# A change to a kernel

A Trainium2 kernel in raw Bass. Each change is traced through the code before it is run; then its result is given, and at the end why.

## The inputs

From the reference program:

~~~python
D_MODEL = 1024
BATCH = 1
SEQ = 256
DEPTH = 1
MEM_LEN = 256
NORM_EPS = 1e-6
A_GROUPS = ((128, 1), (512, 4), (2048, 16))
A_N_GROUPS = len(A_GROUPS)
A_HEADS = 4
A_HEAD_DIM = 128
A_WIDTH = A_HEADS * A_HEAD_DIM
BLOCK = 128
R_HEAD = 64
R_HEADS = 8
R_WIDTH = R_HEADS * R_HEAD
R_DECAY_LORA = 64
R_AAA_LORA = 64
R_GATE_LORA = 128
R_GN_EPS = 64e-5
C_HEADS = 4
C_HEAD_DIM = 128
C_WIDTH = C_HEADS * C_HEAD_DIM
ROPE_THETA = 500000.0
ROT_DIM = A_HEAD_DIM // 4
N_BRANCH = 3
BRANCH_WIDTH = 512
N_EXPERTS = 32
TOP_K = 4
D_FF = D_MODEL
SWIGLU_ALPHA = 1.702
SWIGLU_LIMIT = 7.0
MOE_ROWS = 256
A_QKV_COLS = A_N_GROUPS * A_WIDTH
R_COLS = 3 * R_WIDTH + R_DECAY_LORA + R_AAA_LORA + R_GATE_LORA
R_SPLITS = (R_WIDTH, 2 * R_WIDTH, 3 * R_WIDTH, 3 * R_WIDTH + R_DECAY_LORA,
            3 * R_WIDTH + R_DECAY_LORA + R_AAA_LORA)
GATE_COLS = N_BRANCH * D_MODEL
OFF_AQ = 0
OFF_AK = OFF_AQ + A_QKV_COLS
OFF_AV = OFF_AK + A_QKV_COLS
OFF_R = OFF_AV + A_QKV_COLS
~~~

The reference program's inputs, by name, type and shape:

~~~text
x: float32 [1, 256, 1024]
mem: float32 [1, 256, 1024]
positions: int32 [1, 256]
norm_mix: float32 [1, 1024]
w_in: float32 [1, 1024, 9984]
b_gate: float32 [1, 3072]
a_q_gain: float32 [1, 128]
a_k_gain: float32 [1, 128]
r_mu: float32 [1, 1792]
r_w0: float32 [1, 512]
r_w2: float32 [1, 64, 512]
r_a0: float32 [1, 512]
r_a2: float32 [1, 64, 512]
r_g2: float32 [1, 128, 512]
r_k_k: float32 [1, 512]
r_k_a: float32 [1, 512]
r_r_k: float32 [1, 8, 64]
r_ln_w: float32 [1, 512]
r_ln_b: float32 [1, 512]
mem_norm: float32 [1, 1024]
w_mem_kv: float32 [1, 1024, 1024]
c_q_gain: float32 [1, 128]
c_k_gain: float32 [1, 128]
w_branch: float32 [1, 3, 512, 1024]
w_out: float32 [1, 1024, 1024]
norm_ffn: float32 [1, 1024]
router_w: float32 [1, 1024, 32]
router_b: float32 [1, 32]
exp_w1: float32 [1, 32, 1024, 2048]
exp_b1: float32 [1, 32, 2048]
exp_w2: float32 [1, 32, 1024, 1024]
exp_b2: float32 [1, 32, 1024]
~~~

## The kernel

This version passes the check below. Parts that the changes do not touch are left out, as marked.

~~~python
import math
from contextlib import ExitStack
import concourse.bass as bass
from concourse import mybir
# ... lines 5 to 10 stand in the diff
P = 128
D = 1024
T = 256
NT = T // P
KC = D // P
W = 512
HEADS, HD = 4, 128
# ... lines 18 to 41 left out
OFF_CQ = OFF_R + R_COLS
OFF_GATE = OFF_CQ + W
# ... lines 44 to 53 left out
ORDER = [("vec", 0), ("normx", 0), ("rz", 0), ("angle", 0), ("rz", 1), ("rz", 2), ("rz", 3), ("normm", 0), ("kk_raw", 0), ("lora", 0),
# ... lines 55 to 58 left out
         ("av", 1), ("seq", 0), ("attn_s", 1), ("seq", 1), ("attn_t", 1), ("seq", 2), ("aq", 2), ("seq", 3), ("ak", 2),
         ("gn", 0), ("av", 2), ("gn2", 0), ("attn_s", 2), ("gates", (1, 0)), ("gates", (1, 1)), ("attn_t", 2),
         ("gates", (1, 2)), ("gates", (1, 3)), ("outA", 0), ("gates", (0, 0)), ("gates", (0, 1)), ("gates", (0, 2)),
# ... lines 62 to 77 stand in the diff
TURNS = GROUP * PIECES // SLOTS
QUADS = E // GROUP
def build(nc, A, out):
    ctx = ExitStack()
    with ctx:
        def sb(name, shape, dt=F32):
            return ctx.enter_context(nc.sbuf_tensor(name, shape, dt))
        sems = {}
        def S(name):
# ... lines 87 to 97 stand in the diff
        merged = sb("merged", [P, KC, T])
        EA = sb("EA", [P, 8, 1024])
        vecT = sb("vecT", [P, NROWS])
# ... lines 101 to 130 left out
            return rows[r0:r0 + n, :]
        def row_source(name):
# ... lines 133 to 139 stand in the diff
            return ap.rearrange("p (m t) -> p m t", t=CH)
        r_, k_, v_, bv = FA[:, 0, :], FA[:, 1, :], FA[:, 2, :], FA[:, 4, :]
        wag = FA[:, 3, 0:2 * T].rearrange("p (a t) -> p a t", t=T)
# ... lines 143 to 152 left out
        zq, zk = A1[:, 0, :].rearrange("p (t n) -> p t n", t=NT), A1[:, 1, :].rearrange("p (t n) -> p t n", t=NT)
        qT, kT = ch(A1[:, 2, :]), ch(A1[:, 3, :])
        vv, O = A1[:, 4, :].rearrange("p (t n) -> p t n", t=NT), A1[:, 5, :].rearrange("p (t n) -> p t n", t=NT)
# ... lines 156 to 171 stand in the diff
        def piece_no(g, j, s):
# ... lines 173 to 179 stand in the diff
        def products(eng, g, j, s):
            reached(eng, f"slot_used{piece_slot(j, s)}", piece_no(g, j, s) + 1)
        family = {"mT": "hT", "nT": "hT", "kt": "vt", "bt": "vt", "lak": "lab", "lrb": "lab", "lrk": "lab", "lw": "lora",
                  "la": "lora", "lg": "lora", "ck": "qk", "cq": "qk", "aq": "qk", "ak": "qk", "av": "cv", "ckT": "qkT",
                  "cqT": "qkT", "aqT": "qkT", "akT": "qkT", "bn": "gn", "gm": "gn", "gv": "gn"}
        ledger, by_kind, in_bank = {}, {}, []
        def Filled(kind):
            return S(f"{family.get(kind, kind)}_filled")
        def Drained(kind):
            return S(f"{family.get(kind, kind)}_drained")
        def filled(eng, kind, *idx):
            b, n = ledger[(kind, idx)]
            eng.wait_ge(Filled(kind), n)
            return banks[b]
        def drained(eng, kind, *idx):
            eng.wait_ge(Drained(kind), ledger[(kind, idx)][1])
# ... lines 196 to 198 left out
        def prob(g, t):
            if g < NG:
                nk = 128 * (t + 1)
# ... lines 202 to 207 left out
        def reached(eng, name, value):
            if not isinstance(value, int) or value > 0:
                eng.wait_ge(S(name), value)
# ... lines 211 to 224 left out
        xgT = EA[:, 3, 512:1024].rearrange("p (k c) -> p k c", c=CAP)
        glu, sig = EA[:, 4, 0:W], EA[:, 4, W:2 * W]
# ... lines 227 to 233 stand in the diff
        block = ctx.enter_context(nc.Block())
        @block.tensor
        def _(pe):
            mm = nc.tensor.matmul
            def claim(kind, *idx):
                b = len(in_bank) % 8
                if len(in_bank) >= 8:
                    drained(pe, in_bank[-8][0], *in_bank[-8][1])
                f = family.get(kind, kind)
                by_kind[f] = by_kind.get(f, 0) + 1
                ledger[(kind, idx)] = (b, by_kind[f])
                in_bank.append((kind, idx))
                return banks[b]
            def done(ins, kind):
                ins.then_inc(Filled(kind), 1)
            def vec(_):
                pe.wait_ge(S("ident_landed"), 16)
                pe.wait_ge(S("rows_landed"), 16 * len(ROWS))
                done(nc.tensor.transpose(claim("vec")[:, 0:NROWS], rows[0:NROWS, :], ident[0:NROWS, 0:NROWS]), "vec")
            def turn(kind, src, sem):
# ... lines 254 to 256 left out
            def turn_tile(kind, src, t):
                for half in range(2):
                    bank = claim(kind, t, half)
                    for j in range(4):
# ... lines 261 to 282 stand in the diff
                drained(pe, "rz", 13)
                for p in range(PAIRS):
                    for kind, lhs, rhs in (("lw", w2a[0:64, p * P:(p + 1) * P], wag[0:64, 0, :]),
# ... lines 286 to 297 stand in the diff
                        pe.wait_ge(S("rot_done"), srckind[1] * NT + t + 1)
                    else:
                        drained(pe, srckind[1], t)
                    bank = claim(kind, t)
                    for h in range(HEADS):
                        ins = nc.tensor.transpose(bank[:, h * P:(h + 1) * P], src[:, t, h * P:(h + 1) * P], ident)
                    done(ins, kind)
            def ck(_):
# ... lines 306 to 322 stand in the diff
            def kkn(_):
                pe.wait_ge(S("const_landed"), 16)
# ... lines 325 to 338 left out
            def tok(_):
# ... lines 340 to 347 left out
            def L(_):
# ... lines 349 to 368 left out
            def inv_b(l):
# ... lines 370 to 380 left out
            def seq(c):
# ... lines 382 to 423 left out
            def gn(_):
                for c in range(NCH):
                    drained(pe, "sY", c)
                for half in range(2):
                    done(mm(claim("gm", half)[:, :], cc("jblk"), yB[:, half * W:(half + 1) * W], start=True, stop=True), "gm")
            def gn2(_):
                pe.wait_ge(S("gnsq_ready"), 1)
# ... lines 431 to 443 stand in the diff
                        for t in range(NT):
                            pe.wait_ge(S("rot_done"), (g * 2 + i) * NT + t + 1)
                            bank = claim(kind, g, t)
# ... lines 447 to 462 left out
            def attn_t(g):
                for t, part, h0, nh, nk, k0 in tile_parts(g):
                    pr_, _ = prob(g, t)
                    pe.wait_ge(S("probs_ready"), NT * ORDER_ATTN.index(g) + t + 1)
# ... lines 467 to 473 left out
                for t in range(NT):
                    _, pt = prob(g, t)
                    parts = [p for p in tile_parts(g) if p[0] == t]
                    for p in parts:
                        drained(pe, "pT", g, t, p[1])
                    if g < NG:
                        for tt in range(NT):
                            drained(pe, "av", g, tt)
                    else:
                        for tt in range(NT):
                            drained(pe, "cv", tt)
# ... lines 485 to 493 left out
            def out_heads(n):
                for t in range(NT):
                    pe.wait_ge(S("o_ready"), NT * (n - 1) + t + 1)
                    bank = claim("oT", n, t)
                    for h in range(HEADS):
                        ins = nc.tensor.transpose(bank[:, h * P:(h + 1) * P], O[:, t, h * P:(h + 1) * P], ident)
# ... lines 500 to 510 stand in the diff
                        else:
# ... lines 512 to 523 stand in the diff
                                     start=(kc == 0), stop=(kc == KC - 1))
                        done(ins, "wo")
                        if t:
                            (turn_x, logits)[half](t - 1)
            def turn_x(t):
                for half in range(2):
                    drained(pe, "wo", t, half)
# ... lines 531 to 635 left out
        def _(dve):
# ... lines 637 to 640 left out
                ins.then_inc(S("dve_step"), 1)
                dve.wait_ge(S("dve_step"), steps[0])
# ... lines 643 to 648 stand in the diff
                drained(dve, "vec")
                link(ts(omm[:, :], vcol("r_mu", 0, 14), -1.0, 1.0, ALU.mult, ALU.add))
# ... lines 651 to 678 left out
            def scaled(name, src, dst, sem, i):
                dve.wait_ge(S("rstd_ready"), NORMS.index(name) + 1)
                for t in range(NT):
                    ts(dst[:, t, :], src[:, t, :], rst[:, i + t:i + t + 1], None, ALU.mult).then_inc(S(sem), 1)
            def turned(kind, gain, dst):
                for t in range(NT):
                    turned_tile(kind, gain, dst, t)
            def turned_tile(kind, gain, dst, t):
                for half in range(2):
                    ps = filled(dve, kind, t, half)
                    drain(tt(dst[:, 4 * half:4 * half + 4, t * P:(t + 1) * P],
                             ps[:, :].rearrange("p (a b) -> p a b", b=P),
# ... lines 691 to 704 stand in the diff
                    drain(stt(d, ps[:, 0:T - 1], vcol("r_mu", n), d, ALU.mult, ALU.add), "rz")
            def kk_raw(_):
                drained(dve, "rz", 13)
# ... lines 708 to 750 left out
            def ck(_):
# ... lines 752 to 754 left out
            def cq(_):
# ... lines 756 to 763 left out
            def attn_s(g):
                m_new, m_old = mx[:, g % 2, :, :], mx[:, (g + 1) % 2, :, :]
                n_at = ORDER_ATTN.index(g)
                for t in range(NT):
                    pr_, _ = prob(g, t)
                    parts = [p for p in tile_parts(g) if p[0] == t]
                    for _t, part, h0, nh, nk, k0 in parts:
# ... lines 771 to 777 left out
                        drained(dve, "sc", g, t, part)
# ... lines 779 to 785 left out
            def attn_t(g):
                n_at = ORDER_ATTN.index(g)
                for t in range(NT):
                    ps = filled(dve, "pv", g, t)
                    dve.wait_ge(S("probs_ready"), NT * n_at + t + 1)
                    if g in (0, NG):
                        if g == 0 and t == 0:
                            for tt_ in range(NT):
                                dve.wait_ge(S("oT_filled"), ledger[("oT", (1, tt_))][1])
# ... lines 795 to 806 left out
                        tt(o3, o3, each(mx[:, 3, t, :], HD), ALU.mult).then_inc(S("o_ready"), 1)
# ... lines 808 to 813 stand in the diff
                        tt(merged[:, c, :], ps[:, 0:T], sg[c % 2], ALU.mult).then_inc(S("pj_drained"), 1)
                    else:
                        tt(gp[c % 2], ps[:, 0:T], sg[c % 2], ALU.mult).then_inc(S("pj_drained"), 1)
                        dve.wait_ge(S("pj_drained"), ledger[("pj", (b, c))][1])
                        tt(merged[:, c, :], merged[:, c, :], gp[c % 2], ALU.add).then_inc(S("merged_ready"), 1)
            def L(_):
                for kind, dst, mask in (("lab", LabT, "strict"), ("lak", LakT, "strict"), ("lrb", LrbT, "incl"), ("lrk", LrkT, "incl")):
                    for half in range(2):
                        ps = filled(dve, kind, half)
                        s = slice(half * W, (half + 1) * W)
                        drain(tt(mm64(dst[:, s]), mm64(ps[:, :]), rep(cc(mask), 8), ALU.mult), kind)
# ... lines 825 to 833 left out
            def inv_b(l):
# ... lines 835 to 841 left out
            def seq(c):
# ... lines 843 to 863 left out
            def gn2(_):
# ... lines 865 to 875 left out
                dve.wait_ge(S("pj_filled"), ledger[("pj", (2, KC - 1))][1])
                tt(yT[:, :, :].rearrange("p a b -> p (a b)"), gnd, g_, ALU.mult).then_inc(S("yb_ready"), 1)
            def wo(_):
                for t in range(NT):
                    for half in range(2):
                        ps = filled(dve, "wo", t, half)
                        s = slice(half * W, (half + 1) * W)
                        drain(tt(x[:, t, s], x[:, t, s], ps[:, :], ALU.add), "wo")
# ... lines 884 to 887 left out
            def choose(t):
                dve.wait_ge(S("late_landed"), 16 * 5)
                dve.wait_ge(S("zero_ready"), 1)
                dve.wait_ge(S("rstd_ready"), NORMS.index(("ffn", t)) + 1)
# ... lines 892 to 905 left out
            stages = {"vec": vec, "normx": normx, "angle": angle, "normm": normm, "kk_raw": kk_raw, "rz": rz, "kk": kkn, "bonus": bonus, "tilde": tilde,
# ... lines 907 to 913 stand in the diff
                for t in range(NT):
# ... lines 915 to 917 left out
            for t in range(NT):
                dve.wait_ge(S("rstd_ready"), NORMS.index(("ffn", t)) + 1)
                drained(dve, "wo", t, 1)
                ts(xn[:, t, :], x[:, t, :], rst[:, 4 + t:5 + t], None, ALU.mult).then_inc(S("xn_ready"), 1)
# ... lines 922 to 1010 left out
        def _(act):
            a = nc.scalar
            def drain(ins, kind):
# ... lines 1014 to 1019 stand in the diff
            act.dma_start(posi[:, :], A["positions"].rearrange("o (t p) -> p (o t)", p=P), allow_slow_non_contiguous=True).then_inc(S("pos_landed"), 16)
            def squares(name, i, n, src, junk, wait=True):
                if NORMS.index(name):
                    act.wait_ge(S("squares_ready"), NORMS.index(name))
# ... lines 1024 to 1026 left out
            def vec(_):
                pass
            def normx(_):
                act.wait_ge(S("x_landed"), 16)
                squares("x", 0, NT, lambda t: x[:, t, :], lambda t: A1[:, 3 + t, :])
                act.dma_start(const[:, P:NCONST], A["consts"][:, P:NCONST]).then_inc(S("const_landed"), 16)
                for i, name in enumerate(("a_q_gain", "a_k_gain", "c_q_gain", "c_k_gain")):
                    act.dma_start(gains[:, i, :], A[name].to_broadcast([P, HD])).then_inc(S("gains_landed"), 16)
# ... lines 1035 to 1040 stand in the diff
                act.wait_ge(S("angle_ready"), 1)
                rs = A1[:, 5, 128:128 + NT * HALF].rearrange("p (t k) -> p t k", t=NT)
                rc = A1[:, 5, 192:192 + NT * HALF].rearrange("p (t k) -> p t k", t=NT)
# ... lines 1044 to 1046 left out
                a.activation(trig[:, :, ROT + HALF:2 * ROT], rs, ACT.Sin).then_inc(S("trig_ready"), 1)
            dst_rz = [ch(r_), ch(k_), ch(v_), wag]
# ... lines 1049 to 1056 stand in the diff
                drained(act, "rz", 13)
                a.activation(wag[0:64, 0, :], wag[0:64, 0, :], ACT.Tanh).then_inc(S("wlo_ready"), 1)
                a.activation(wag[:, 1, :], wag[:, 1, :], ACT.Sigmoid).then_inc(S("wlo_ready"), 1)
                for p in range(PAIRS):
                    ps = filled(act, "lw", p)
                    drain(a.activation(ch(sgw)[:, p, :], ps[:, 0:T], ACT.Sigmoid, bias=vcol("r_w0", p)), "lw")
                    ps = filled(act, "la", p)
                    drain(a.activation(ch(a_)[:, p, :], ps[:, 0:T], ACT.Sigmoid, bias=vcol("r_a0", p)), "la")
                    ps = filled(act, "lg", p)
                    drain(copy(ch(g_)[:, p, :], ps[:, 0:T]), "lg")
# ... lines 1067 to 1069 left out
            def ck(_):
# ... lines 1071 to 1076 left out
            def cv(_):
                for t in range(NT):
                    ps = filled(act, "cv", t)
                    drain(copy(vv[:, t, :], ps[:, :]), "cv")
            def evac_T(kind, idx, dst):
                t = idx[-1]
                ps = filled(act, kind, *idx)
                drain(copy(dst[:, :, t * P:(t + 1) * P], ps[:, :].rearrange("p (h k) -> p h k", k=P)), kind)
            def cq(_):
# ... lines 1086 to 1099 left out
            def attn_s(g):
# ... lines 1101 to 1114 left out
            def attn_t(g):
                for t, part, h0, nh, nk, k0 in tile_parts(g):
                    _, pt = prob(g, t)
                    ps = filled(act, "pT", g, t, part)
                    drain(copy(pt[:, h0:h0 + nh, :, :].rearrange("p h b k -> p (h b k)"), ps[:, 0:nh * nk]), "pT")
                if g == NG:
                    outs(1)
            def outs(n):
                for t in range(NT):
                    ps = filled(act, "oT", n, t)
                    if n == 2:
                        act.wait_ge(S("pj_filled"), ledger[("pj", (1, KC - 1))][1])
                    drain(copy(yT[:, :, t * P:(t + 1) * P], ps[:, :].rearrange("p (h k) -> p h k", k=P)), "oT")
            def gates(part):
# ... lines 1129 to 1134 stand in the diff
                    drain(a.activation(sg[c % 2], ps[:, 0:T], ACT.Sigmoid, bias=vcol("b_gate", 8 * b + c)), "gz")
            def tok(_):
                for kind, dst in (("vt", Vt), ("kt", Kt), ("bt", Bt)):
                    for half in range(2):
                        ps = filled(act, kind, half)
                        drain(copy(dst[:, half * W:(half + 1) * W], ps[:, :]), kind)
# ... lines 1141 to 1144 left out
            def av(g):
                for t in range(NT):
                    ps = filled(act, "av", g, t)
                    drain(copy(vv[:, t, :], ps[:, :]), "av")
            def inv(l):
                if l:
                    for half in range(2):
                        ps = filled(act, "iT", l, half)
                        drain(copy(Tm[:, half * W:(half + 1) * W], ps[:, :]), "iT")
            def gn2(_):
                drained(act, "gv", 1)
                a.activation(gnr, gnr, ACT.Sqrt).then_inc(S("gn_root"), 1)
# ... lines 1157 to 1163 stand in the diff
                for half in range(2):
                    drained(act, "wo", t, half)
# ... lines 1166 to 1169 left out
            def expert(g, j, n):
                k = GROUP * g + j
                for i, bank in enumerate((U0, U1)):
                    products(act, g, j, 2 * i + 1)
                    reached(act, "tu_filled", 2 * k)
                    copy(usb[:, i * W:(i + 1) * W], bank[:, :]).then_inc(S("u_evac"), 1)
# ... lines 1176 to 1179 left out
                copy(GTw, GB[:, 0:T]).then_inc(S("gt_evac"), 1)
                products(act, g, j, 5)
                copy(ysb, YB[:, :]).then_inc(S("y_evac"), 1)
            def serve(r):
                if isinstance(r, int):
                    act.wait_ge(S("gate_turned"), 1)
                    copy(GTw, GB[:, 0:T]).then_inc(S("gt_evac"), 1)
# ... lines 1187 to 1198 left out
        def _(pool):
# ... lines 1200 to 1210 left out
            def normx(_):
# ... lines 1212 to 1214 left out
            def ck(_):
                for t in range(NT):
                    root(8 + 4 * t, HEADS, HD)
            def cq(_):
# ... lines 1219 to 1265 left out
            def inv(l):
# ... lines 1267 to 1270 left out
                else:
                    pool.wait_ge(S("iT_filled"), ledger[("iT", (l, 1))][1])
# ... lines 1273 to 1287 left out
        def _(sp):
            sp.dma_start(x[:, :, :], A["x"].rearrange("o (t p) n -> p (o t) n", p=P)).then_inc(S("x_landed"), 16)
# ... lines 1290 to 1306 stand in the diff
                w2 = A["exp_w2"][0, bass.ds(e, 1), :, :].rearrange("o (k p) n -> p (o k) n", p=P)
# ... lines 1308 to 1327 stand in the diff
            sp.dma_start(b1raw.rearrange("p (q f) -> p q f", f=P),
# ... lines 1329 to 1339 stand in the diff
            def load_groups(r, first):
                with sp.Fori(first, QUADS) as g:
# ... lines 1342 to 1344 left out
            sp.wait_ge(S("flag_ready"), 1)
# ... lines 1346 to 1349 left out
            sp.wait_ge(S("all_added"), 1)
            sp.dma_start(out.rearrange("o (t p) n -> p (o t) n", p=P), x[:, :, :]).then_inc(S("out_written"), 16)
# ... lines 1352 to 1370 stand in the diff
    def put(name, val):
        a, n = CONST[name]
# ... lines 1373 to 1410 left out
~~~

## The check

Each version is built for the chip and then run in the instruction-level simulator with its race detector on. The run must end, and the outputs must be finite and agree with the reference within bounds. A version can fail by a data race, a semaphore race, a deadlock, NaN or inf, wrong values, a read of memory that it has not written, or a refusal by the build. The simulator fills memory that was never written with NaN and refuses most reads of bytes that still belong to an earlier tile. The race detector takes semaphore waits and drains, with what follows from them, as order. Queue order serves between TensorE's matmuls and transposes, except in the row-tile case below; on another engine it does not order a compute instruction's write after an earlier compute instruction's read, whatever the distance. It also counts as data races, when nothing orders them, two engines on one PSUM bank and 32-partition quadrant, reads included; two matmuls from different row tiles of one tiling mode into one bank and quadrant; and two Pool instructions in which different Q7 cores both read or both write the same 16 partitions, the cores being counted from each operand's start partition. A wait on an engine's compute instruction covers its earlier compute instructions. Most reads of SBUF or PSUM bytes last written under another tensor's name are refused, padding included.

## Change 1, to the kernel above

~~~diff
--- before.py
+++ after.py
@@ -5,6 +5,7 @@
 from concourse.alu_op_type import AluOpType as ALU
 import numpy as np
 F32 = mybir.dt.float32
+F32R = mybir.dt.float32r
 I32 = mybir.dt.int32
 ACT = mybir.ActivationFunctionType
 AX = mybir.AxisListType.X
@@ -62,16 +63,37 @@
          ("gates", (0, 3)), ("wo", 0)]
 NORMS = ["x", "mem"] + [("ck", t) for t in range(NT)] + [("cq", t) for t in range(NT)] + \
     [(k, g, t) for g in range(NG) for k in "qk" for t in range(NT)] + [("ffn", t) for t in range(NT)]
+def quarters(stage, arg):
+    return {"rz": 4 if arg != 3 else 2, "cq": 4, "aq": 4, "ak": 4, "av": 4, "gates": 2}.get(stage, 0)
 def weight_loads():
-    out = [("r", i) for i in range(4)] + [("mk", 0), ("mv", 0), ("cq", 0)]
-    for st, a in ORDER:
-        if st in ("aq", "ak", "av"):
-            out += [(st, a)]
+    lasts = {"ck": 5, "cv": 5, "gates": 3.3, "L": 4.5, "tok": 3, "attn_s": 3, "attn_t": 3, "inv_a": 1, "inv_b": 2, "seq": 2}
+    out, free, held, now, q, after = {}, [0.0] * RAW, [-1] * RAW, 0.0, 0, -1
+    for i, (st, a) in enumerate(ORDER):
+        names = {"rz": [("r", a, h) for h in range(2 if a != 3 else 1)], "ck": [("mk", 0, 0), ("mk", 0, 1)],
+                 "cv": [("mv", 0, 0), ("mv", 0, 1)]}.get(st, [])
+        if st in ("cq", "aq", "ak", "av"):
+            names = [(st, a, 0), (st, a, 1)]
         if st == "gates":
-            b, part = a
-            out += {0: [("g0", b), ("wb", b)], 2: [("g1", b)]}.get(part, [])
-    return out + [("wo", 0), ("wo", 1)]
-RING = 4
+            names = [("g", a[0], a[1])] + ([("wb", a[0], a[1] // 2)] if a[1] % 2 == 0 else [])
+        takes = lasts.get(st, quarters(st, a))
+        for n, name in enumerate(names):
+            slot = free.index(min(free))
+            after, held[slot] = max(after, held[slot]), -1
+            if name[0] in PLAIN:
+                out[name] = (None, slot, after)
+                held[slot] = ORDER.index((st, (a[0], a[1] + 1))) if st == "gates" else i
+                free[slot] = now + takes * (2 if st == "gates" else 1)
+            else:
+                out[name] = (q, slot, after)
+                free[slot] = now + 2 * n - 2
+                q += 2
+        now += takes
+    return out
+PLAIN = ("mk", "mv", "wb")
+RAW = 3
+QUARTERS = 4
+FIRST_QUARTER = {o: sum(quarters(*p) for p in ORDER[:i]) for i, o in enumerate(ORDER)}
+NQ = sum(quarters(*o) for o in ORDER)
 PIECES = 6
 SLOTS = 8
 GROUP = 4
@@ -87,11 +109,19 @@
             if name not in sems:
                 sems[name] = ctx.enter_context(nc.semaphore(name))
             return sems[name]
+        with ExitStack() as until_experts:
+            def part(name, shape):
+                return until_experts.enter_context(nc.sbuf_tensor(name, shape, F32R))
+            w_hi, w_lo = part("w_hi", [P, QUARTERS, 1024]), part("w_lo", [P, QUARTERS, 1024])
+            until_experts.enter_context(nc.sbuf_tensor("raw_slot_0", [P, 2048], F32))
+            h_lo = part("h_lo", [P, KC, T])
         ring = sb("ring", [P, PIECES, 4096])
+        with ExitStack() as until_experts:
+            h_hi = part("h_hi", [P, KC, T])
+        xn = sb("xn", [P, NT, D])
         const = sb("const", [P, NCONST])
         gains = sb("gains", [P, 4, HD])
         x = sb("x", [P, NT, D])
-        hT = sb("hT", [P, KC, T])
         A1 = sb("A1", [P, 6, 1024])
         PY = sb("PY", [P, 4096])
         PP, yT = PY[:, 0:3072], PY[:, 3072:4096].rearrange("p (h t) -> p h t", t=T)
@@ -133,7 +163,7 @@
             if name == "r_r_k":
                 return A[name].rearrange("o (a c) b -> (o a) (c b)", c=2)
             return A[name].rearrange("o (a b) -> (o a) b", b=P)
-        FA = ring[:, RING:PIECES, :].rearrange("p a (b c) -> p (a b) c", c=1024)
+        FA = ring[:, 4:PIECES, :].rearrange("p a (b c) -> p (a b) c", c=1024)
         def ch(ap):
             return ap.rearrange("p (a t) -> p a t", t=T)
         def mm64(ap):
@@ -156,16 +186,37 @@
         hx = PP[:, 0:2048].rearrange("p (t n) -> p t n", t=NT)
         memx = A1[:, 0:2, :]
         rows = A1[:, 2, 0:P]
-        memT = merged
+        memT, h32 = merged, merged
         sg = [A1[:, 0, 0:T], A1[:, 0, T:2 * T]]
         gp = [A1[:, 1, 0:T], A1[:, 1, T:2 * T]]
         loads = weight_loads()
-        load_no = {n: i for i, n in enumerate(loads)}
-        base = [sum(1 for i in range(len(loads)) if i % RING == s) if s < RING else 0 for s in range(SLOTS)]
-        def weights(eng, name):
-            i = load_no[name]
-            eng.wait_ge(S(f"slot_landed{i % RING}"), 16 * (i // RING + 1))
-            return ring[:, i % RING, :]
+        raw_slots = [ring[:, 2, 0:2048], ring[:, 3, 0:2048], ring[:, 3, 2048:4096]]
+        wo_slots = [A1[:, 2:6, :].rearrange("p a b -> p (a b)"), ring[:, 3, :]]
+        raw_no, in_slot = {}, [0] * RAW
+        for name, (q, slot, _) in loads.items():
+            in_slot[slot] += 1
+            raw_no[name] = in_slot[slot]
+        quarter_of = {q + i: (name, i) for name, (q, slot, _) in loads.items() if q is not None for i in range(2)}
+        def raw(eng, name):
+            slot = loads[name][1]
+            eng.wait_ge(S(f"raw_landed{slot}"), 16 * raw_no[name])
+            return raw_slots[slot]
+        def raw_quarter(eng, q):
+            name, i = quarter_of[q]
+            w = raw(eng, name)
+            if name[0] in ("r", "g"):
+                return w.rearrange("p (k n) -> p k n", n=256)[:, :, i * P:(i + 1) * P]
+            return w[:, i * 1024:(i + 1) * 1024].rearrange("p (k n) -> p k n", n=W)
+        def to_split(done, upto, stage):
+            while done[0] < min(upto, NQ) and loads[quarter_of[done[0]][0]][2] < stage:
+                yield done[0]
+                done[0] += 1
+        def part_quarter(parts, q):
+            name, i = quarter_of[q]
+            return parts[:, q % QUARTERS, :].rearrange("p (k n) -> p k n", n=P if name[0] in ("r", "g") else W)
+        quarter_done = {}
+        def quarter_used(eng, q):
+            eng.wait_ge(*quarter_done[q])
         slots = [ring[:, s, :] for s in range(PIECES)] + [A1[:, 2:6, :].rearrange("p a b -> p (a b)"), PY[:, :]]
         def piece_slot(j, s):
             return (PIECES * j + s) % SLOTS
@@ -173,7 +224,7 @@
             return TURNS * g + (PIECES * j + s) // SLOTS
         def piece(eng, g, j, s):
             i = piece_slot(j, s)
-            eng.wait_ge(S(f"slot_landed{i}"), 16 * base[i] + 16 * piece_no(g, j, s) + 16)
+            eng.wait_ge(S(f"slot_landed{i}"), 16 * piece_no(g, j, s) + 16)
             return slots[i]
         def piece_used(ins, j, s):
             ins.then_inc(S(f"slot_used{piece_slot(j, s)}"), 1)
@@ -227,7 +278,6 @@
         lin, actT = EA[:, 5, 0:W], EA[:, 5, W:2 * W]
         ysb = EA[:, 6, 0:W]
         usb = A1[:, 0, :]
-        xn = hT[:, :, :].rearrange("p a b -> p (a b)").rearrange("p (t n) -> p t n", t=NT)
         hnT = A1[:, 0:2, :].rearrange("p a (b t) -> p (a b) t", t=T)
         XG, U0, U1, TU, YB, C0, C1, GB = banks
         LO, HI = slice(0, CAP), slice(CAP, 2 * CAP)
@@ -261,22 +311,42 @@
                         c = 4 * half + j
                         ins = nc.tensor.transpose(bank[:, j * P:(j + 1) * P], src[:, t, c * P:(c + 1) * P], ident)
                     done(ins, kind)
-            def channel_chunk(bank, w, c, rhs, nk=KC, width=W):
-                for kc in range(nk):
-                    ins = mm(bank[:, 0:T], w[:, kc * width + c * P:kc * width + (c + 1) * P], rhs[:, kc, :],
-                             start=(kc == 0), stop=(kc == nk - 1))
-                return ins
+            def channel_quarter(kind, idx, q):
+                bank = claim(kind, *idx)
+                pe.wait_ge(S("w_lo_ready"), q + 1)
+                hi, lo = part_quarter(w_hi, q), part_quarter(w_lo, q)
+                for kc in range(KC):
+                    mm(bank[:, 0:T], hi[:, kc, :], h_hi[:, kc, :], start=(kc == 0), stop=False)
+                    mm(bank[:, 0:T], hi[:, kc, :], h_lo[:, kc, :], start=False, stop=False)
+                    ins = mm(bank[:, 0:T], lo[:, kc, :], h_hi[:, kc, :], start=False, stop=(kc == KC - 1))
+                done(ins, kind)
+                quarter_done[q] = (Filled(kind), ledger[(kind, tuple(idx))][1])
+            def token_quarters(kind, idx, q0):
+                tiles = [claim(kind, *idx, t) for t in range(NT)]
+                for q in range(q0, q0 + 4):
+                    pe.wait_ge(S("w_lo_ready"), q + 1)
+                    hi, lo = part_quarter(w_hi, q), part_quarter(w_lo, q)
+                    for t, bank in enumerate(tiles):
+                        for k in range(2):
+                            kc, ts_ = 2 * (q - q0) + k, slice(t * P, (t + 1) * P)
+                            mm(bank[:, :], h_hi[:, kc, ts_], hi[:, k, :], start=(kc == 0), stop=False)
+                            mm(bank[:, :], h_hi[:, kc, ts_], lo[:, k, :], start=False, stop=False)
+                            ins = mm(bank[:, :], h_lo[:, kc, ts_], hi[:, k, :], start=False, stop=(kc == KC - 1))
+                        if q == q0 + 3:
+                            done(ins, kind)
+                    if q < q0 + 3:
+                        quarters_used[0] += 1
+                        ins.then_inc(S("quarter_used"), 1)
+                        quarter_done[q] = (S("quarter_used"), quarters_used[0])
+                    else:
+                        quarter_done[q] = (Filled(kind), ledger[(kind, (*idx, NT - 1))][1])
+            quarters_used = [0]
             def rz(i):
                 if i == 0:
-                    for t in range(NT):
-                        for half in range(2):
-                            drained(pe, "hT", t, half)
-                w = weights(pe, ("r", i))
-                width = W if i < 3 else 256
-                for c in range(width // P):
-                    bank = claim("rz", 4 * i + c)
-                    ins = channel_chunk(bank, w, c, hT, width=width)
-                    done(ins, "rz")
+                    pe.wait_ge(S("h_lo_ready"), 4)
+                q = FIRST_QUARTER[("rz", i)]
+                for c in range(quarters("rz", i)):
+                    channel_quarter("rz", (4 * i + c,), q + c)
             def lora(_):
                 pe.wait_ge(S("lora_landed"), 48)
                 pe.wait_ge(S("wlo_ready"), 2)
@@ -286,12 +356,17 @@
                                            ("la", w2a[64:128, p * P:(p + 1) * P], wag[64:128, 0, :]),
                                            ("lg", g2w[:, p * P:(p + 1) * P], wag[:, 1, :])):
                         done(mm(claim(kind, p)[:, 0:T], lhs, rhs, start=True, stop=True), kind)
-            def token_tile(kind, t, src, w):
-                bank = claim(kind, t)
-                for kc in range(KC):
-                    ins = mm(bank[:, :], src[:, kc, t * P:(t + 1) * P], w[:, kc * W:(kc + 1) * W],
-                             start=(kc == 0), stop=(kc == KC - 1))
-                done(ins, kind)
+            def memory_tiles(kind, weight):
+                tiles = [claim(kind, t) for t in range(NT)]
+                for h in range(2):
+                    w = raw(pe, (weight, 0, h))
+                    for t, bank in enumerate(tiles):
+                        for k in range(4):
+                            kc = 4 * h + k
+                            ins = mm(bank[:, :], memT[:, kc, t * P:(t + 1) * P], w[:, k * W:(k + 1) * W],
+                                     start=(kc == 0), stop=(kc == KC - 1))
+                        if h:
+                            done(ins, kind)
             def heads_turn(kind, srckind, src):
                 for t in range(NT):
                     if srckind[0] == "A":
@@ -306,17 +381,11 @@
                 for t in range(NT):
                     for half in range(2):
                         drained(pe, "mT", t, half)
-                w = weights(pe, ("mk", 0))
-                for t in range(NT):
-                    token_tile("ck", t, memT, w)
+                memory_tiles("ck", "mk")
             def cv(_):
-                w = weights(pe, ("mv", 0))
-                for t in range(NT):
-                    token_tile("cv", t, memT, w)
+                memory_tiles("cv", "mv")
             def cq(_):
-                w = weights(pe, ("cq", 0))
-                for t in range(NT):
-                    token_tile("cq", t, hT, w)
+                token_quarters("cq", (), FIRST_QUARTER[("cq", 0)])
             def ckq_T(_):
                 heads_turn("ckT", ("C", "ck"), zk)
                 heads_turn("cqT", ("C", "cq"), zq)
@@ -431,13 +500,7 @@
                 for half in range(2):
                     done(mm(claim("gv", half)[:, :], cc("jblk"), gnq[:, half * W:(half + 1) * W], start=True, stop=True), "gv")
             def az(kind, g):
-                w = weights(pe, (kind, g))
-                for t in range(NT):
-                    bank = claim(kind, g, t)
-                    for kc in range(KC):
-                        ins = mm(bank[:, :], hT[:, kc, t * P:(t + 1) * P], w[:, kc * W:(kc + 1) * W],
-                                 start=(kc == 0), stop=(kc == KC - 1))
-                    done(ins, kind)
+                token_quarters(kind, (g,), FIRST_QUARTER[(kind, g)])
             def attn_s(g):
                 if g < NG:
                     for i, (kind, src) in enumerate((("aqT", zq), ("akT", zk))):
@@ -500,11 +563,9 @@
                     done(ins, "oT")
             def gates(part):
                 b, i = part
-                wb = weights(pe, ("wb", b))
-                wg = weights(pe, (f"g{i // 2}", b))
                 for c in (2 * i, 2 * i + 1):
-                    bank = claim("gz", b, c)
-                    done(channel_chunk(bank, wg, c % 4, hT), "gz")
+                    channel_quarter("gz", (b, c), FIRST_QUARTER[("gates", part)] + c - 2 * i)
+                    wb = raw(pe, ("wb", b, i // 2))
                     if c == 0:
                         if b == 1:
                             pe.wait_ge(S("yb_ready"), 1)
@@ -512,12 +573,16 @@
                             for t in range(NT):
                                 drained(pe, "oT", 1 if b == 2 else 2, t)
                     bank = claim("pj", b, c)
-                    done(channel_chunk(bank, wb, c, yT, nk=HEADS, width=D), "pj")
+                    for k in range(HEADS):
+                        ins = mm(bank[:, 0:T], wb[:, k * W + c % 4 * P:k * W + (c % 4 + 1) * P], yT[:, k, :],
+                                 start=(k == 0), stop=(k == HEADS - 1))
+                    done(ins, "pj")
             def wo(_):
                 pe.wait_ge(S("merged_ready"), (NG - 1) * KC)
                 for t in range(NT):
                     for half in range(2):
-                        w = weights(pe, ("wo", half))
+                        pe.wait_ge(S(f"wo_landed{half}"), 16)
+                        w = wo_slots[half]
                         bank = claim("wo", t, half)
                         for kc in range(KC):
                             ins = mm(bank[:, :], merged[:, kc, t * P:(t + 1) * P], w[:, kc * W:(kc + 1) * W],
@@ -643,6 +708,12 @@
             def drain(ins, kind):
                 ins.then_inc(Drained(kind), 1)
             tt, ts, stt = v.tensor_tensor, v.tensor_scalar, v.scalar_tensor_tensor
+            split, stage_no = [0], [0]
+            def low_parts(n):
+                for q in to_split(split, n, stage_no[0]):
+                    dve.wait_ge(S("w_hi_ready"), q + 1)
+                    tt(part_quarter(w_lo, q), raw_quarter(dve, q), part_quarter(w_hi, q).bitcast(F32),
+                       ALU.subtract).then_inc(S("w_lo_ready"), 1)
             def vec(_):
                 ps = filled(dve, "vec")
                 drain(v.tensor_copy(vecT[:, :], ps[:, 0:NROWS]), "vec")
@@ -691,14 +762,21 @@
                              each(vcol(gain, 4 * half, 4), P), ALU.mult), kind)
             def normx(_):
                 scaled("x", x, hx, "h_ready", 0)
-                turned("hT", "norm_mix", hT)
+                turned("hT", "norm_mix", h32)
+                for i in range(4):
+                    t, half = i // 2, i % 2
+                    s = (slice(None), slice(4 * half, 4 * half + 4), slice(t * P, (t + 1) * P))
+                    dve.wait_ge(S("h_hi_ready"), i + 1)
+                    drained(dve, "hT", t, half)
+                    tt(h_lo[s], h32[s], h_hi[s].bitcast(F32), ALU.subtract).then_inc(S("h_lo_ready"), 1)
             def normm(_):
                 scaled("mem", memx, memx, "memn_ready", 2)
                 turned("mT", "mem_norm", memT)
             dst_rz = [ch(r_), ch(k_), ch(v_), wag]
             def rz(i):
-                for c in range(4 if i < 3 else 2):
+                for c in range(quarters("rz", i)):
                     n = 4 * i + c
+                    low_parts(n + QUARTERS)
                     ps = filled(dve, "rz", n)
                     dve.wait_ge(S("rz_scaled"), n + 1)
                     d = dst_rz[i][:, c, 1:T]
@@ -808,6 +886,7 @@
             def gates(part):
                 b, i = part
                 for c in (2 * i, 2 * i + 1):
+                    low_parts(FIRST_QUARTER[("gates", part)] + c - 2 * i + QUARTERS)
                     ps = filled(dve, "pj", b, c)
                     drained(dve, "gz", b, c)
                     if ORDER_GATES.index(b) == 0:
@@ -907,7 +986,11 @@
                       "ck": ck, "cq": cq, "attn_s": attn_s, "attn_t": attn_t, "gates": gates, "L": L, "inv_a": inv,
                       "inv_b": inv_b, "aq": lambda g: az("aq", g), "ak": lambda g: az("ak", g),
                       "seq": seq, "gn": gn, "gn2": gn2, "wo": wo}
-            for st, arg in ORDER:
+            for i, (st, arg) in enumerate(ORDER):
+                stage_no[0] = i
+                n = quarters(st, arg)
+                if st not in ("vec", "normx"):
+                    low_parts(FIRST_QUARTER[(st, arg)] + (n if st in ("cq", "aq", "ak", "av") else 1 if n else 0) + QUARTERS - 1)
                 if st in stages:
                     stages[st](arg)
             def one_hot(e):
@@ -1014,6 +1097,13 @@
                 ins.then_inc(Drained(kind), 1)
             def copy(o, i):
                 return a.activation(o, i, ACT.Copy)
+            split, stage_no = [0], [0]
+            def high_parts(n):
+                for q in to_split(split, n, stage_no[0]):
+                    src = raw_quarter(act, q)
+                    if q >= QUARTERS:
+                        quarter_used(act, q - QUARTERS)
+                    copy(part_quarter(w_hi, q), src).then_inc(S("w_hi_ready"), 1)
             act.dma_start(ident, A["consts"][:, 0:P]).then_inc(S("ident_landed"), 16)
             for name in list(ROWS)[0::2]:
                 act.dma_start(row_tile(name), row_source(name)).then_inc(S("rows_landed"), 16)
@@ -1035,6 +1125,11 @@
                 act.dma_start(w2a[0:64, :], A["r_w2"][0]).then_inc(S("lora_landed"), 16)
                 act.dma_start(w2a[64:128, :], A["r_a2"][0]).then_inc(S("lora_landed"), 16)
                 act.dma_start(g2w, A["r_g2"][0]).then_inc(S("lora_landed"), 16)
+                for i in range(4):
+                    t, half = i // 2, i % 2
+                    s = (slice(None), slice(4 * half, 4 * half + 4), slice(t * P, (t + 1) * P))
+                    drained(act, "hT", t, half)
+                    copy(h_hi[s], h32[s]).then_inc(S("h_hi_ready"), 1)
             def angle(_):
                 act.wait_ge(S("mem_landed"), 16)
                 squares("mem", 2, NT, lambda t: memx[:, t, :], lambda t: A1[:, 3 + t, :])
@@ -1049,8 +1144,9 @@
             def rz(i):
                 if i == 0:
                     act.wait_ge(S("omm_ready"), 1)
-                for c in range(4 if i < 3 else 2):
+                for c in range(quarters("rz", i)):
                     n = 4 * i + c
+                    high_parts(n + QUARTERS)
                     ps = filled(act, "rz", n)
                     a.activation(dst_rz[i][:, c, :], ps[:, 0:T], ACT.Copy, scale=omm[:, n:n + 1]).then_inc(S("rz_scaled"), 1)
             def lora(_):
@@ -1129,6 +1225,7 @@
                 b, i = part
                 n0 = ORDER_GATES.index(b) * KC
                 for c in (2 * i, 2 * i + 1):
+                    high_parts(FIRST_QUARTER[("gates", part)] + c - 2 * i + QUARTERS)
                     ps = filled(act, "gz", b, c)
                     if c >= 2 or n0:
                         act.wait_ge(S("pj_drained"), n0 + c - 1)
@@ -1157,7 +1254,11 @@
             stages = {"vec": vec, "normx": normx, "angle": angle, "rz": rz, "lora": lora, "kk": kkn, "ck": ck, "cv": cv, "cq": cq,
                       "ckq_T": ckq_T, "tilde": tilde, "attn_s": attn_s, "attn_t": attn_t, "outA": lambda _: outs(2), "gates": gates,
                       "tok": tok, "av": av, "inv_a": inv, "aq": lambda g: az("aq", g), "ak": lambda g: az("ak", g), "gn2": gn2}
-            for st, arg in ORDER:
+            for i, (st, arg) in enumerate(ORDER):
+                stage_no[0] = i
+                n = quarters(st, arg)
+                if st not in ("vec", "normx"):
+                    high_parts(FIRST_QUARTER[(st, arg)] + (n if st in ("cq", "aq", "ak", "av") else 1 if n else 0) + QUARTERS - 1)
                 if st in stages:
                     stages[st](arg)
             for t in range(NT):
@@ -1290,17 +1391,17 @@
             for name in list(ROWS)[1::2]:
                 sp.dma_start(row_tile(name), row_source(name)).then_inc(S("rows_landed"), 16)
             w_in, w_b, w_o, w_kv = A["w_in"][0], A["w_branch"][0], A["w_out"][0], A["w_mem_kv"][0]
-            def source(kind, i):
+            def source(kind, i, h):
                 cols = {"r": OFF_R + W * i, "cq": OFF_CQ, "aq": W * i, "ak": A_COLS + W * i, "av": 2 * A_COLS + W * i,
-                        "g0": OFF_GATE + D * i, "g1": OFF_GATE + D * i + W}
+                        "g": OFF_GATE + D * i}
+                if kind in ("r", "g"):
+                    return w_in[:, cols[kind] + 256 * h:cols[kind] + 256 * (h + 1)]
+                rows_ = slice(512 * h, 512 * (h + 1))
                 if kind in cols:
-                    c = cols[kind]
-                    return w_in[:, c:c + (256 if (kind, i) == ("r", 3) else W)]
+                    return w_in[rows_, cols[kind]:cols[kind] + W]
                 if kind == "wb":
-                    return w_b[i]
-                if kind == "wo":
-                    return w_o[:, W * i:W * (i + 1)]
-                return w_kv[:, 0:W] if kind == "mk" else w_kv[:, W:2 * W]
+                    return w_b[i][:, W * h:W * (h + 1)]
+                return w_kv[rows_, 0:W] if kind == "mk" else w_kv[rows_, W:2 * W]
             def load_piece(e, g, j, s):
                 i = piece_slot(j, s)
                 w1 = A["exp_w1"][0, bass.ds(e, 1), :, :].rearrange("o (k p) n -> p (o k) n", p=P)
@@ -1308,20 +1409,37 @@
                 reached(sp, f"slot_used{i}", piece_no(g, j, s))
                 src, n = (w1[:, :, s * W:(s + 1) * W], W) if s < 4 else (w2[:, 4 * (s - 4):4 * (s - 3), :], D)
                 sp.dma_start(slots[i].rearrange("p (k n) -> p k n", n=n), src).then_inc(S(f"slot_landed{i}"), 16)
-            last_use = last_filled
-            for n, (kind, i) in enumerate(loads):
-                if n >= RING:
-                    k2, idx = last_use(loads[n - RING])
-                    filled(sp, k2, *idx)
+            def load_wo(half):
+                if half == 0:
+                    drained(sp, "oT", 2, NT - 1)
+                else:
+                    for slot in (1, 2):
+                        last = occupant[slot]
+                        if loads[last][0] is not None:
+                            sp.wait_ge(S("w_lo_ready"), loads[last][0] + 2)
+                        else:
+                            filled(sp, "pj", last[1], 4 * last[2] + 3)
+                sp.dma_start(wo_slots[half].rearrange("p (k n) -> p k n", n=W),
+                             w_o[:, W * half:W * (half + 1)].rearrange("(k p) n -> p k n", p=P)).then_inc(S(f"wo_landed{half}"), 16)
+            occupant = {}
+            for n, (name, (q, slot, _)) in enumerate(loads.items()):
+                if slot in occupant:
+                    old = occupant[slot]
+                    if loads[old][0] is not None:
+                        sp.wait_ge(S("w_lo_ready"), loads[old][0] + 2)
+                    elif old[0] == "wb":
+                        filled(sp, "pj", old[1], 4 * old[2] + 3)
+                    else:
+                        filled(sp, {"mk": "ck", "mv": "cv"}[old[0]], NT - 1)
+                occupant[slot] = name
+                if n == 3:
+                    sp.dma_start(memx, A["mem"].rearrange("o (t p) n -> p (o t) n", p=P)).then_inc(S("mem_landed"), 16)
                 if n == len(loads) - 1:
-                    drained(sp, "oT", 2, NT - 1)
-                    load_piece(1, 0, 1, 0)
-                if n == 2:
-                    sp.dma_start(memx, A["mem"].rearrange("o (t p) n -> p (o t) n", p=P)).then_inc(S("mem_landed"), 16)
-                src = source(kind, i)
-                rows_, cols_ = src.shape
-                dst = ring[:, n % RING, 0:rows_ // P * cols_].rearrange("p (k n) -> p k n", n=cols_)
-                sp.dma_start(dst, src.rearrange("(k p) n -> p k n", p=P)).then_inc(S(f"slot_landed{n % RING}"), 16)
+                    load_wo(0)
+                src = source(*name)
+                dst = raw_slots[slot].rearrange("p (k n) -> p k n", n=src.shape[1])
+                sp.dma_start(dst, src.rearrange("(k p) n -> p k n", p=P)).then_inc(S(f"raw_landed{slot}"), 16)
+            load_wo(1)
             sp.wait_ge(S("zero_ready"), 1)
             for half, s in enumerate((0, CAP)):
                 sp.dma_start(ysb[s:s + E, :], A["exp_b2"][0, :, half * W:(half + 1) * W]).then_inc(S("late_landed"), 16)
@@ -1329,11 +1447,11 @@
                          A["exp_b1"][0].rearrange("e (c f) -> (e c) f", f=P).rearrange("(q p) f -> p q f", p=P)).then_inc(S("late_landed"), 16)
             sp.dma_start(rw, A["router_w"][0].rearrange("(k p) e -> p k e", p=P)).then_inc(S("late_landed"), 16)
             sp.dma_start(rbias, A["router_b"].to_broadcast([P, E])).then_inc(S("late_landed"), 16)
+            filled(sp, "gz", 0, KC - 1)
             filled(sp, "pj", 0, KC - 1)
-            for m in (7, 0, 3, 4, 5, 1, 2):
-                if m < RING:
-                    k2, idx = last_use(loads[[i for i in range(len(loads)) if i % RING == m][-1]])
-                    filled(sp, k2, *idx)
+            for m in (0, 1, 2, 4, 5, 7, 3, 6):
+                if m == 3:
+                    filled(sp, "wo", NT - 1, 1)
                 load_piece(m // PIECES, 0, m // PIECES, m % PIECES)
             for m in range(SLOTS, GROUP * PIECES):
                 load_piece(m // PIECES, 0, m // PIECES, m % PIECES)
@@ -1352,19 +1470,6 @@
             sp.wait_ge(S("out_written"), 16)
 ORDER_ATTN = [a for s, a in ORDER if s == "attn_s"]
 ORDER_GATES = [a[0] for s, a in ORDER if s == "gates" and a[1] == 0]
-def last_filled(load):
-    kind, i = load
-    if kind == "r":
-        return "rz", ((3, 7, 11, 13)[i],)
-    if kind in ("mk", "mv", "cq"):
-        return {"mk": "ck", "mv": "cv", "cq": "cq"}[kind], (NT - 1,)
-    if kind in ("aq", "ak", "av"):
-        return kind, (i, NT - 1)
-    if kind == "wo":
-        return "wo", (NT - 1, i)
-    if kind == "wb":
-        return "pj", (i, KC - 1)
-    return "gz", (i, 3 if kind == "g0" else 7)
 def shape_constants():
     p = np.arange(P)[:, None]
     c = np.zeros((P, NCONST), np.float32)
~~~

### Trace

**Step 1. Hunks in order.**
- `F32R` is added.
- `weight_loads` now plans three half-size raw slots, quarter numbers `q`, and a stage limit `after`.
- `w_hi`, `w_lo`, `h_lo` are allocated and freed before `ring`. `h_hi` is allocated and freed before `xn`. `hT` goes.
- `FA` uses the literal 4; `h32` shares `merged` with `memT`.
- New helpers `raw`, `raw_quarter`, `to_split`, `quarter_used`; semaphores `raw_landed*`. `base` goes.
- PE: `channel_quarter`, `token_quarters`, `memory_tiles`, `wo_slots`.
- DVE: `low_parts`, `h_lo`. ACT: `high_parts`, `h_hi`.
- SP: new sources, load loop, `load_wo`, expert piece order.

**Step 2. Overlay addresses.** `w_hi` is 4·1024·4 = 16384 bytes per partition, `w_lo` the same, `raw_slot_0` 8192, `h_lo` 8·256·4 = 8192: 49152, three ring slots of 16384. Reading the freed stack as reused, `w_hi` is ring slot 0, `w_lo` slot 1, and slot 2 holds the placeholder and then `h_lo`. Raw slot 0 is `ring[:, 2, 0:2048]`, so no raw DMA touches `h_lo`. `part` closes over the rebound `until_experts`, so `h_hi` enters the second stack, and its 8192 bytes equal those of `xn`. The total is unchanged, `xn` replacing `hT`. Every read uses its writer's name: raw and `FA` are `ring`, the split parts are themselves.

**Step 3. h split and `merged`.** Is `h32` safe when `normm` writes `memT` over it? ACT copies after `drained(act, "hT", t, half)`. DVE waits `h_hi_ready` and its own drain before the subtraction. PE starts rz after `pe.wait_ge(S("h_lo_ready"), 4)`. DVE's own read-then-write is not ordered by its queue, but rz(0) on DVE waits `filled(dve, "rz", n)`, which follows PE's wait for 4. `normm` comes later in `ORDER`. Both reads are therefore ordered before the write.

**Step 4. Plan, first trips.** `free=[0,0,0]`, `now=0`. r(0,0) takes slot 0 (free −2); r(0,1) takes slot 0 again (free 0). So SP holds the second load until `w_lo_ready >= 2`. ACT at rz(0) copies q=0 and 1, then waits `raw_landed0 >= 32`. DVE subtracts q=0 and 1, giving 2; SP loads. There is no cycle. r(1,0) is in slot 0 after `w_lo_ready >= 4`, r(1,1) in slot 1, which is empty; there `n == 3` issues the mem DMA. ACT needs `mem_landed` only at angle, after rz(0). rz(0) at c=3 asks for q=6, in r(1,1), issued just after mem. It closes.

**Step 5. Buffers of four.** For q≥4 ACT waits `quarter_used(act, q - QUARTERS)` before overwriting `w_hi[q%4]`. PE used q−4 only after `w_lo_ready`, so DVE's read of `w_hi` is finished too. DVE writes `w_lo` after `w_hi_ready >= q+1`, which carries the same order. A raw slot is reloaded at `loads[old][0] + 2`, when both quarters are subtracted; each subtraction follows ACT's read. In `token_quarters` the `quarter_used` increment sits on the last matmul of t=1; the Trainium skill's TensorE page states that matmuls complete in program order, so it covers t=0. No matmul gets two increments, since q0+3 uses only `done`.

**Step 6. Token stage deadlock?** At cq, `high_parts(q0 + 4 + 3)` reaches q0+6 and waits for q0+2 used inside PE's own cq. PE needs `w_lo_ready` q0+3, which DVE makes earlier in its loop. The claims need only earlier drains. Quarters q0+4 to q0+6 need their raw loads; `to_split` skips those whose `after` is not below the stage. At gates c, ACT waits for FIRST+c, the gz it would await next anyway. No cycle.

**Step 7. Can `after` equal the stage of its own quarter?** A `wb` is held until gates part+1, so a g load taking that slot would be skipped for ever. Taking T as the start of av 1, and its two oldest slots as free by then (the state from the left-out `ORDER` lines is unseen), av 2 leaves frees T+24, T+26, T+22. g(1,0) takes 22→31, wb(1,0) takes 24→39.6. g(1,1) at 36.3 takes the 26 slot, not the wb slot. g(1,2) takes 31→40.6, wb(1,1) takes 34.3→49.2. g(1,3) takes 39.6, after = gates(1,1), already past. g(0,0) 40.6, wb(0,0) 43.9, g(0,1) 47.2, g(0,2) 49.2 with after = gates(1,3), wb(0,1) 50.5, g(0,3) 53.8. Every `after` is below its stage. The b=2 gates stand in left-out lines and stay unchecked.

**Step 8. `wo` loads.** `load_wo(0)` sits ahead of g(0,3) and waits `drained(sp, "oT", 2, NT - 1)`. ACT asks for g(0,3) no earlier than gates(0,1), c=3, after outA. Users of A1 rows 2–5 shown (q, k, v, O) end with that transpose. `load_wo(1)` writes `ring[:, 3, :]` after the last occupants of slots 1 and 2. PE waits `wo_landed{half}`.

**Step 9. Handover to experts.** `filled(sp, "gz", 0, KC - 1)` and `pj` precede slots 0, 1, 2: the last reads of `w_hi`, `w_lo`, `h_lo` and raw slot 0 are done. Slots 3 and 6 wait `filled(sp, "wo", NT - 1, 1)`. `slot_landed` now counts pieces only, matching the dropped `base`. `xn` is written after `drained(dve, "wo", t, 1)`, past PE's last read of `h_hi`. The late DMAs into EA still follow the oT drain.

**Step 10. PSUM and operands.** `token_quarters` and `memory_tiles` hold two banks open; each is claimed separately, so their `start` flags clear different banks. Claims and `done` run in the same tile order, so ledger counts hold. Output widths 256 and 512 fit a bank. F32R operands are written by ACT or DVE as F32R and read back through `bitcast(F32)`; both matmul operands are F32R. hi·hi + hi·lo + lo·hi omits only lo·lo. Chunk indices: r and g use 8×128; token quarters cover kc 2(q−q0)+k, 0 to 7.

**Step 11. Semaphore identity.** Can a wait on `raw_landed` be met by the next DMA? The next is issued only after the earlier occupant's consumers have passed their waits, through `w_lo_ready` or pj/ck/cv filled. `wo_landed` has one DMA each.

**Step 12. Weighing.** No fault was found in the printed lines. The riskiest access is ACT's overwrite of `w_hi[q%4]`, closed by `quarter_used(act, q - QUARTERS)`. The remaining doubts are the unseen middle of `ORDER`, whose slot plan could deadlock, and F32R rules of the builder. The forecast is a pass.

Verdict before the run: it passes the check (chance of passing: 75 in 100).

### Result

The version passed the check.

## Why change 1 passed

A near version deadlocked:

~~~text
DeadlockException: Deadlock detected!
simulate(): machine quiescent with 17 timeline(s) still parked — deadlock:
  core 0 I-436: parked on SemWait { wait: SyncWait { sync_type: semaphore, id: 111, ant_name: Some("memn_ready"), wait_mode: sem_ge_imm, wait_value: Some(1), wait_reg: None }, receive_overhead_ns: 12 }
  core 0 I-5435: parked on SemWait { wait: SyncWait { sync_type: semaphore, id: 222, ant_name: Some("w_hi_ready"), wait_mode: sem_ge_imm, wait_value: Some(15), wait_reg: None }, receive_overhead_ns: 11 }
[cut]
~~~

From that version to this one (the hunks that bear on the fault; 2 others are left out):

~~~diff
--- before.py
+++ after.py
@@ -68,6 +68,6 @@
 def weight_loads():
     lasts = {"ck": 5, "cv": 5, "gates": 3.3, "L": 4.5, "tok": 3, "attn_s": 3, "attn_t": 3, "inv_a": 1, "inv_b": 2, "seq": 2}
-    out, free, now, q = {}, [0.0] * RAW, 0.0, 0
-    for st, a in ORDER:
+    out, free, held, now, q, after = {}, [0.0] * RAW, [-1] * RAW, 0.0, 0, -1
+    for i, (st, a) in enumerate(ORDER):
         names = {"rz": [("r", a, h) for h in range(2 if a != 3 else 1)], "ck": [("mk", 0, 0), ("mk", 0, 1)],
                  "cv": [("mv", 0, 0), ("mv", 0, 1)]}.get(st, [])
@@ -79,9 +79,11 @@
         for n, name in enumerate(names):
             slot = free.index(min(free))
+            after, held[slot] = max(after, held[slot]), -1
             if name[0] in PLAIN:
-                out[name] = (None, slot)
+                out[name] = (None, slot, after)
+                held[slot] = ORDER.index((st, (a[0], a[1] + 1))) if st == "gates" else i
                 free[slot] = now + takes * (2 if st == "gates" else 1)
             else:
-                out[name] = (q, slot)
+                out[name] = (q, slot, after)
                 free[slot] = now + 2 * n - 2
                 q += 2
@@ -206,4 +208,8 @@
                 return w.rearrange("p (k n) -> p k n", n=256)[:, :, i * P:(i + 1) * P]
             return w[:, i * 1024:(i + 1) * 1024].rearrange("p (k n) -> p k n", n=W)
+        def to_split(done, upto, stage):
+            while done[0] < min(upto, NQ) and loads[quarter_of[done[0]][0]][2] < stage:
+                yield done[0]
+                done[0] += 1
         def part_quarter(parts, q):
             name, i = quarter_of[q]
@@ -703,12 +709,10 @@
                 ins.then_inc(Drained(kind), 1)
             tt, ts, stt = v.tensor_tensor, v.tensor_scalar, v.scalar_tensor_tensor
-            split = [0]
+            split, stage_no = [0], [0]
             def low_parts(n):
-                while split[0] < min(n, NQ):
-                    q = split[0]
+                for q in to_split(split, n, stage_no[0]):
                     dve.wait_ge(S("w_hi_ready"), q + 1)
                     tt(part_quarter(w_lo, q), raw_quarter(dve, q), part_quarter(w_hi, q).bitcast(F32),
                        ALU.subtract).then_inc(S("w_lo_ready"), 1)
-                    split[0] += 1
             def vec(_):
                 ps = filled(dve, "vec")
@@ -983,5 +987,6 @@
                       "inv_b": inv_b, "aq": lambda g: az("aq", g), "ak": lambda g: az("ak", g),
                       "seq": seq, "gn": gn, "gn2": gn2, "wo": wo}
-            for st, arg in ORDER:
+            for i, (st, arg) in enumerate(ORDER):
+                stage_no[0] = i
                 n = quarters(st, arg)
                 if st not in ("vec", "normx"):
@@ -1093,13 +1098,11 @@
             def copy(o, i):
                 return a.activation(o, i, ACT.Copy)
-            split = [0]
+            split, stage_no = [0], [0]
             def high_parts(n):
-                while split[0] < min(n, NQ):
-                    q = split[0]
+                for q in to_split(split, n, stage_no[0]):
                     src = raw_quarter(act, q)
                     if q >= QUARTERS:
                         quarter_used(act, q - QUARTERS)
                     copy(part_quarter(w_hi, q), src).then_inc(S("w_hi_ready"), 1)
-                    split[0] += 1
             act.dma_start(ident, A["consts"][:, 0:P]).then_inc(S("ident_landed"), 16)
             for name in list(ROWS)[0::2]:
@@ -1252,5 +1255,6 @@
                       "ckq_T": ckq_T, "tilde": tilde, "attn_s": attn_s, "attn_t": attn_t, "outA": lambda _: outs(2), "gates": gates,
                       "tok": tok, "av": av, "inv_a": inv, "aq": lambda g: az("aq", g), "ak": lambda g: az("ak", g), "gn2": gn2}
-            for st, arg in ORDER:
+            for i, (st, arg) in enumerate(ORDER):
+                stage_no[0] = i
                 n = quarters(st, arg)
                 if st not in ("vec", "normx"):
~~~

The weak point is prefetch across a raw slot that holds an unsplit weight. The rz quarters are 4+4+4+2 = 14, so q = 14 is the first quarter after them, likely cq's. In `rz(2)`, n = 11, `low_parts(n + QUARTERS)` reaches q = 14.

In the near version nothing limited that. `dve.wait_ge(S("w_hi_ready"), q + 1)` is the printed wait that gives the message's I-5435 its value 15. ACT cannot make that copy until the raw load lands. SP issues loads in order and, before reusing a "mk" or "mv" slot, waits for ck or cv to be filled. PE's `ck` waits for the mT drains, which come from DVE's `normm`, after rz in `ORDER`. DVE is still in rz, so `memn_ready` stays 0; I-436, likely PE, waits for 1. That closes the cycle.

Now `held` records the stage that frees a plain weight's slot, and `after` is a running maximum, so it also covers loads queued behind a blocked one. `loads[quarter_of[done[0]][0]][2] < stage` stops both engines short of q = 14 until that stage is past. The rule comes from the code: an in-order stream must not wait on work that needs its own later instructions. The middle of `ORDER` is not printed.

On a chip. No chip run of this version is shown, and a pass in the simulator leaves that open.

The trace in hindsight. The forecast was right. Step 6 names the guard ("`to_split` skips those whose `after` is not below the stage") and step 7 tests it for gates. No step walks q = 14 in rz, where the near version hung, so the real risk is only partly closed.

Step 6 is false in "At gates c, ACT waits for FIRST+c, the gz it would await next anyway": the last q split is FIRST + c − 2i + 3, so `quarter_used` is asked for FIRST + c − 2i − 1, the quarter before the one awaited next. The conclusion of no cycle stands.

Step 7 guessed the slot state at av 1 and left b = 2 unchecked; its printed figures recount correctly. The result settles, for the simulator, the doubts that step 12 leaves about the unseen `ORDER` and the F32R rules.

To carry over. When several in-order engines prefetch through a shared slot ring, take the first item past each stage boundary and follow its slot's previous holder to the instruction that frees it. If that needs a later instruction of the prefetching engine, look for the line that limits the prefetch.
